# A change to a kernel

A Trainium2 kernel in Tile for eight cores. Each change is traced through the code before it is run; then its result is given, and at the end why.

## The inputs

From the reference program:

~~~python
D_MODEL = 1024
BATCH = 1
SEQ = 512
DEPTH = 2
GRID_W = 64
CTX_LEN = 256
N_MIXERS = 2
RET_HEADS = 4
RET_QK_DIM = D_MODEL // RET_HEADS
RET_V_DIM = 2 * D_MODEL // RET_HEADS
RET_CHUNK = 128
ROPE_BASE = 10000.0
NA_HEADS = 16
NA_HEAD_DIM = D_MODEL // NA_HEADS
NA_MAX_KH = 8
NA_KW = 16
FFN_DIM = 2816
CONV_W = 3
NORM_EPS = 1e-6
kernel_name = "hybrid_retention_natten_convffn_dit"
_drawn_inputs = setup_float32
def setup_float32(seed: int = 0) -> dict:
    key = jax.random.key(0)
    ks = jax.random.split(key, 24)
    f32 = jnp.float32
    n_ret = (DEPTH + 1) // 2
    n_na = DEPTH // 2
    kh = min(NA_MAX_KH, SEQ // GRID_W)
    nrm = lambda k, shape, fan_in: jax.random.normal(k, shape, f32) * fan_in ** -0.5
    hk = RET_HEADS * RET_QK_DIM
    hv = RET_HEADS * RET_V_DIM
    dlog0 = jnp.asarray(np.log(-np.log(1.0 - 2.0 ** (-5.0 - np.arange(RET_HEADS)))).astype(np.float32))
    return {
        "x": jax.random.normal(ks[0], (BATCH, SEQ, D_MODEL), f32),
        "c": jax.random.normal(ks[1], (BATCH, D_MODEL), f32),
        "ctx": jax.random.normal(ks[2], (BATCH, CTX_LEN, D_MODEL), f32),
        "c_ctx": jax.random.normal(ks[3], (D_MODEL,), f32),
        "ada_w": nrm(ks[4], (DEPTH, D_MODEL, 6 * D_MODEL), D_MODEL),
        "ada_b": 0.02 * jax.random.normal(ks[5], (DEPTH, 6 * D_MODEL), f32),
        "norm1_w": 1.0 + 0.02 * jax.random.normal(ks[6], (DEPTH, D_MODEL), f32),
        "norm2_w": 1.0 + 0.02 * jax.random.normal(ks[7], (DEPTH, D_MODEL), f32),
        "ret_w_in": nrm(ks[8], (n_ret, D_MODEL, 2 * hk + 2 * hv), D_MODEL),
        "ret_decay_fwd": dlog0[None] + 0.01 * jax.random.normal(ks[9], (n_ret, RET_HEADS), f32),
        "ret_decay_bwd": dlog0[None] + 0.01 * jax.random.normal(ks[10], (n_ret, RET_HEADS), f32),
        "ret_w_out": nrm(ks[11], (n_ret, hv, D_MODEL), hv),
        "na_w_qkv": nrm(ks[12], (n_na, D_MODEL, 3 * D_MODEL), D_MODEL),
        "na_rpb": 0.02 * jax.random.normal(ks[13], (n_na, NA_HEADS, 2 * kh - 1, 2 * NA_KW - 1), f32),
        "na_w_out": nrm(ks[14], (n_na, D_MODEL, D_MODEL), D_MODEL),
        "ffn_w_up": nrm(ks[15], (DEPTH, D_MODEL, 2 * FFN_DIM), D_MODEL),
        "ffn_conv_w": nrm(ks[16], (DEPTH, CONV_W, 2 * FFN_DIM), CONV_W),
        "ffn_conv_b": 0.02 * jax.random.normal(ks[17], (DEPTH, 2 * FFN_DIM), f32),
        "ffn_w_down": nrm(ks[18], (DEPTH, FFN_DIM, D_MODEL), FFN_DIM),
        "final_norm_w": 1.0 + 0.02 * jax.random.normal(ks[19], (D_MODEL,), f32),
    }
def setup_float32(seed=0):
    import zlib
    import numpy as np
    out = dict(_drawn_inputs(seed))
    spreads = {}
    factors = {'norm1_w': 2.852,
     'norm2_w': 3.109,
     'na_rpb': 49.229,
     'ffn_conv_b': 3.662,
     'final_norm_w': 7.915}
    for name, (base, spread) in spreads.items():
        noise = np.random.default_rng([zlib.crc32(name.encode()), seed]).standard_normal(out[name].shape)
        drawn = base * np.exp(spread * noise) if base else spread * noise
        out[name] = __import__('jax').numpy.asarray(drawn.astype(out[name].dtype))
    for name, factor in factors.items():
        out[name] = (out[name] * factor).astype(out[name].dtype)
    return out
def setup_inputs():
    return {k: jnp.asarray(v).astype(jnp.bfloat16) for k, v in setup_float32(0).items()}
~~~

## The kernel

This version passes the check below. Parts that the changes do not touch are left out, as marked.

~~~python
from collections import deque
from contextlib import ExitStack
import ml_dtypes
import numpy as np
import concourse.bass as bass
from concourse import mybir
from concourse.libnrt import PhysicalAddress, get_dma_mask_from_physical, logical_to_physical_core_id
BF = mybir.dt.bfloat16
F32 = mybir.dt.float32
ALU = mybir.AluOpType
ACT = mybir.ActivationFunctionType
AX = mybir.AxisListType
EPS = 1e-6
ALL = [list(range(8))]
WM = [128, 128, 96]
NWROW = [0, 2, 1, 3]
KOFF = [0, 64, 192, 256]
NVAR = [0, 1, 1, 2]
def input_shard_spec():
    return {
        "ret_decay_fwd": (None, ("core_a", "core_b")),
        "ret_decay_bwd": (None, ("core_a", "core_b")),
    }
def _consts():
# ... lines 25 to 39 left out
    pair64 = (p[:, None] % 64 == p[None, :] % 64).astype(np.float32)
    pair32 = (p[:, None] % 32 == p[None, :] % 32).astype(np.float32)
# ... lines 42 to 63 left out
    return cb, mk, cf32, np.tile(rope, (4, 1))
def kernel(tc, ins, outs):
    nc = tc.nc
    V, S, G, PE = nc.vector, nc.scalar, nc.gpsimd, nc.tensor
# ... lines 68 to 73 left out
    scr = nc.dram_tensor("rpb_scr", [2, 8, 64, 8], BF)
    gscr = nc.dram_tensor("gate_scr", [6, 1024], F32)
    def ld(o, i):
        return nc.sync.dma_start(out=o, in_=i)
    def after(d, i):
        tc.add_manual_dep(d.ins, i.ins.name, mybir.DependencyInfo(
            mybir.DependencyClass.Sync, mybir.DependencyReason.DATA), reason="pace loads")
        return d
    pend = deque()
    bulk = []
    def pace(i, n=1):
        for _ in range(n):
            if pend:
                d = after(pend.popleft()(), i)
                if len(bulk) > 1:
                    after(d, bulk[-2])
                bulk.append(d)
    es = ExitStack()
    with es:
        K = es.enter_context(tc.sbuf_pool(name="keep", bufs=1))
        W = es.enter_context(tc.sbuf_pool(name="wts", bufs=1))
        PS = es.enter_context(tc.psum_pool(name="ps", bufs=1))
        def mmp(nm="mm"):
            return PS.tile([128, 512], F32, name=nm, tag="mm", bufs=5)
        def tpp(shape, dt=BF, nm="tp"):
            return PS.tile(shape, dt, name=nm, tag="tp", bufs=2)
        def warm(p, n):
            for _ in range(n):
                PE.matmul(p[:, 0:512], ident, masks[:, 0:512], start=True, stop=True)
        def smp(shape, nm="sm"):
            return PS.tile(shape, F32, name=nm, tag="sm", bufs=1)
        cb = K.tile([128, 416], BF, name="cb")
        pairb = K.tile([128, 256], BF, name="pairb")
        ident, ropep, bperm, bsel = cb[:, 0:128], cb[:, 128:256], cb[:, 256:384], cb[:, 384:416]
        cf = K.tile([128, 6], F32, name="cf")
        sq32 = K.tile([128, 384], F32, name="sq32")
        off, cfw, cbw, mhalf = cf[:, 0:1], cf[:, 1:3], cf[:, 3:5], cf[:, 5:6]
        id32, pair64, pair32 = sq32[:, 0:128], sq32[:, 128:256], sq32[:, 256:384]
        nwT = K.tile([128, 32], F32, name="nwT")
        cwT = K.tile([128, 6, 8], F32, name="cwT")
        gs1 = K.tile([128, 8, 4], F32, name="gs1")
        gs2 = K.tile([128, 8, 20], F32, name="gs2")
        Am = [K.tile([128, 8, 2], F32, name=f"Am{i}") for i in range(4)]
        Bm = [K.tile([128, 8, 2], F32, name=f"Bm{i}") for i in range(4)]
        GL = K.tile([128, 4, 512], F32, name="GL")
        GC = K.tile([128, 2, 256], F32, name="GC")
        wf = K.tile([128, 512], BF, name="wf")
        bias = K.tile([128, 2, 3, 256], BF, name="bias")
        xl = K.tile([128, 512], BF, name="xl")
        xc = K.tile([128, 256], BF, name="xc")
        onesb = K.tile([128, 1], BF, name="onesb")
        ssl_g = K.tile([64, 8], F32, name="ssl_g")
        ssc_g = K.tile([32, 8], F32, name="ssc_g")
        gol_g = [K.tile([128, 8, 64], BF, name=f"gol_g{f}") for f in range(2)]
        goc_g = K.tile([128, 8, 2, 32], BF, name="goc_g")
        hgl = K.tile([128, 4, 8, 128], BF, name="hgl")
        hgc = K.tile([128, 8, 256], BF, name="hgc")
        act_l = [K.tile([128, 8, 64], BF, name=f"act_l{m}") for m in range(3)]
        act_c = [K.tile([128, 8, 32], BF, name=f"act_c{m}") for m in range(3)]
        ol_g = K.tile([128, 8, 64], BF, name="ol_g")
        hgc4 = hgc[:].rearrange("p R (k t) -> p R k t", k=8)
        def hl(k):
            return hgl[:, k // 2, :, (k % 2) * 64:(k % 2) * 64 + 64]
        ada = W.tile([128, 2, 8, 768], BF, name="ada", tag="slotB")
        w_in = W.tile([128, 8, 3, 256], BF, name="w_in", tag="slotD")
        wout0 = W.tile([128, 16, 1024], BF, name="wout0", tag="slotA1")
        up0 = W.tile([128, 8, 2, 352], BF, name="up0", tag="up")
        qkv = W.tile([128, 8, 3, 128], BF, name="qkv")
        shared = [t[:] for t in (gs1, gs2, ssl_g, ssc_g, *gol_g, goc_g, hgl, hgc, *act_l, *act_c, ol_g)]
        cc = es.enter_context(tc.collective(replica_groups=ALL, shared_outs=shared, sems=38))
        nsem = [0]
        def bcast(o, i, repeat=None, rearrange=None):
            s = cc.sems[nsem[0]]
            nsem[0] += 1
            inc = cc.remote_dma_broadcast_einops(o, i, remote_sem=s, repeat=repeat, rearrange=rearrange)
            cc.wait_inc(s, inc, acquire=[o])
        P1 = ExitStack()
        E = P1.enter_context(tc.sbuf_pool(name="early", bufs=1))
        hT = [E.tile([128, 768], BF, name=f"hT{k}") for k in range(8)]
        adA = E.tile([4, 128], BF, name="adA")
        adB = E.tile([8, 128], BF, name="adB")
        cw = E.tile([8, 704], BF, name="cw")
        masks = K.tile([128, 768], BF, name="masks")
        rp = E.tile([30, 31], BF, name="rp")
        nw = E.tile([32, 128], BF, name="nw")
        dlog = E.tile([128, 2], BF, name="dlog")
        gr = E.tile([128, 6, 8], F32, name="gr")
        grT = E.tile([48, 128], F32, name="grT")
        m1 = E.tile([128, 4], F32, name="m1")
        m2 = E.tile([128, 20], F32, name="m2")
        wsb = E.tile([31, 2, 8, 8], BF, name="wsb")
        zt = E.tile([17, 128], BF, name="zt")
        V.memset(onesb[:], 1.0)
        V.memset(zt[:], 0.0)
        scv = E.tile([128, 8, 4], BF, name="scv")
        Dl = E.tile([128, 896], BF, name="Dl")
        Dc = E.tile([128, 384], BF, name="Dc")
        Cl = E.tile([128, 2, 512], BF, name="Cl")
        rr = K.tile([128, 8], F32, name="rr")
        cvec = E.tile([128, 2, 8], BF, name="cvec")
# ... lines 174 to 179 left out
        for t in range(6):
            xx = W.tile([128, 1024], BF, name=f"x{t}", tag=f"slotC{t}")
# ... lines 182 to 195 left out
        rof = E.tile([128, 144], F32, name="rof")
# ... lines 197 to 199 left out
        MS = ExitStack()
        MS.enter_context(tc.manual_schedule(engines={mybir.EngineType.DVE, mybir.EngineType.PE, mybir.EngineType.Activation, mybir.EngineType.Pool}))
        dummy = K.tile([128, 1], F32, name="dummy")
        S.activation(dummy[:], onesb[:], ACT.Exp)
        th = E.tile([128, 2, 8], F32, name="th")
# ... lines 205 to 207 left out
        slo = scv[:, :, 2:4].rearrange("p k v -> p v k")
        V.tensor_scalar(shi, th[:], 0.5, None, ALU.mult)
        V.scalar_tensor_tensor(slo, th[:], 0.5, shi, ALU.mult, ALU.subtract)
        def mk_ab(i, sh, sc):
            r = NWROW[i] * 8
            V.scalar_tensor_tensor(Am[i][:], sc, 1.0, nwT[:, r:r + 8].unsqueeze(2).broadcast_to([128, 8, 2]), ALU.add, ALU.mult)
            V.tensor_copy(Bm[i][:], sh)
        last_ev = [None, None]
        ss0 = E.tile([128, 6], F32, name="ss0")
        ms0 = E.tile([128, 6], F32, name="ms0")
        rs0 = E.tile([128, 6], F32, name="rs0")
        junk = E.tile([128, 1024], BF, name="junk", tag="pt4")
        junk2 = E.tile([128, 1024], BF, name="junk2", tag="sgl")
        dgs = {}
        def stats(pr):
            t = 2 * pr
            S.activation(junk[:], xt[t][:], ACT.Square, accum_out=ss0[:, t:t + 1])
            t += 1
            if pr == 2:
                S.activation(junk[:], xt[t][:], ACT.Square, accum_out=ss0[:, t:t + 1])
            else:
                V.tensor_tensor_reduce(junk2[:], xt[t][:], xt[t][:], 1.0, 0.0, ALU.mult, ALU.add, ss0[:, t:t + 1])
            a = slice(2 * pr, 2 * pr + 2)
            V.tensor_scalar(ms0[:, a], ss0[:, a], 1.0 / 1024, EPS, ALU.mult, ALU.add)
            G.tensor_tensor(rs0[:, a], ms0[:, a], mhalf.broadcast_to([128, 2]), ALU.pow)
        def diags(pr):
            for t in (2 * pr, 2 * pr + 1):
                d = E.tile([128, 128], BF, name="dg", bufs=4)
                V.tensor_scalar(d[:], ident, rs0[:, t:t + 1], None, ALU.mult)
                dgs[t] = d
        def evac(pr):
            v = 0 if pr < 2 else 1
            for k2 in range(4):
                ps = mmp()
                for kk in range(2):
                    k = 2 * k2 + kk
                    for u in range(2):
                        t = 2 * pr + u
                        PE.matmul(ps[:, kk * 256 + u * 128:kk * 256 + u * 128 + 128], xt[t][:, k * 128:(k + 1) * 128], dgs[t][:],
                                  start=True, stop=True)
                for kk in range(2):
                    k = 2 * k2 + kk
                    o, i = hT[k][:, pr * 256:(pr + 1) * 256], ps[:, kk * 256:(kk + 1) * 256]
                    if k2 % 2 == 0:
                        last_ev[0] = V.tensor_scalar(o, i, Am[0][:, k, v:v + 1], Bm[0][:, k, v:v + 1], ALU.mult, ALU.add)
                    else:
                        last_ev[1] = S.activation(o, i, ACT.Identity, scale=Am[0][:, k, v:v + 1], bias=Bm[0][:, k, v:v + 1])
        def ada_tile(ps, l, j):
            for k in range(8):
                PE.matmul(ps, ada[:, l, k, j * 128:(j + 1) * 128], scv[:, k, :], start=(k == 0), stop=False)
            if j < 2:
                b, n, i = adA, 4, l * 2 + j
            else:
                b, n, i = adB, 8, (l * 2 + j - 2 if j < 4 else 4 + 2 * l + j - 4)
            return PE.matmul(ps, b[:], bsel[0:n, 4 * i:4 * i + 4], start=False, stop=True)
        def fold(o, ps, n):
            return V.tensor_reduce(o.rearrange("p (j v) -> p j v", v=2), ps.rearrange("p (j s v) -> p j v s", s=2, v=2), AX.X, ALU.add)
        stats(0)
        pa = smp([128, 8])
        for j in range(2):
            ada_tile(pa[:, 4 * j:4 * j + 4], 0, j)
# ... lines 269 to 271 left out
        TI = []
        for i in range(2):
            T1 = E.tile([128, 448], F32, name="T1", bufs=2)
            G.iota(T1[:].rearrange("p (a b) -> p a b", b=8), [[1, 56], [64, 8]], base=-48 + 56 * i, channel_multiplier=0,
                   allow_small_or_imprecise_dtypes=True)
            TI.append(T1)
        Tc = E.tile([128, 384], F32, name="Tc", tag="o2")
        G.iota(Tc[:], [[1, 384]], base=-128, channel_multiplier=-1, allow_small_or_imprecise_dtypes=True)
        pn = tpp([128, 32])
        PE.transpose(pn[:], nw[:], ident[0:32, 0:32])
# ... lines 282 to 299 left out
        for k in range(0, 16, 2):
            pend.append(lambda k=k: ld(wout0[:, k:k + 2], wo[:, k:k + 2]))
        def q_up(t, l):
            u = ins["ffn_w_up"][l].rearrange("(k p) n -> p k n", p=128)
            for h in range(2):
                pend.append(lambda h=h: ld(t[:, :, h], u[:, :, bass.ds(pid * 352 + h * 2816, 352)]))
        def q_down(tl, l, lo, hi, step=2):
            d = ins["ffn_w_down"][l].rearrange("(R f) n -> R f n", f=352)
            for i in range(lo, hi, step):
                m, R = i // 8, i % 8
                pend.append(lambda i=i, m=m, R=R: ld(tl(i, step)[0:WM[m]], d[R:R + step, m * 128:m * 128 + WM[m], :].rearrange("R p n -> p R n")))
        q_up(up0, 0)
        qv = ins["na_w_qkv"][0].rearrange("(k p) n -> p k n", p=128)
        wd0a = W.tile([128, 8, 1024], BF, name="wd0a", tag="slotA2")
# ... lines 314 to 322 left out
        for t, o in ((rco, 0), (rsi, 1)):
            G.tensor_tensor(t.rearrange("p (c r) -> p c r", r=8), rof[:, 8 * o:8 * o + 8].unsqueeze(1).broadcast_to([128, 64, 8]),
                            rof[:, 16 + 64 * o:80 + 64 * o].unsqueeze(2).broadcast_to([128, 64, 8]), ALU.mult)
        def decay_scalars():
            nl = E.tile([128, 2], F32, name="nl")
            S.activation(nl[:], dlog[:], ACT.Exp)
            lfb = E.tile([128, 2], F32, name="lfb")
            V.tensor_scalar(lfb[:], nl[:], -1.0, None, ALU.mult)
            bfw = E.tile([128, 2], F32, name="bfw")
            bbw = E.tile([128, 2], F32, name="bbw")
            bo = E.tile([128, 2], F32, name="bo")
            V.tensor_scalar(bfw[:], cfw, lfb[:, 0:1], None, ALU.mult)
            V.tensor_scalar(bbw[:], cbw, lfb[:, 1:2], None, ALU.mult)
            V.tensor_scalar(bo[:, 0:1], off, lfb[:, 0:1], None, ALU.mult)
            V.tensor_scalar(bo[:, 1:2], off, nl[:, 1:2], None, ALU.mult)
            return nl, lfb, bfw, bbw, bo
        def two_sided(dst, t, n, o):
            a = E.tile([128, 512], F32, name="da", tag="ga")
            b = E.tile([128, 512], F32, name="db", tag="gb")
            if o:
                V.tensor_scalar(a[:, 0:n], t[:, 0:n], lfb[:, 0:1], bo[:, 0:1], ALU.mult, ALU.add)
                V.tensor_scalar(b[:, 0:n], t[:, 0:n], nl[:, 1:2], bo[:, 1:2], ALU.mult, ALU.add)
            else:
                V.tensor_scalar(a[:, 0:n], t[:, 0:n], lfb[:, 0:1], None, ALU.mult)
                V.tensor_scalar(b[:, 0:n], t[:, 0:n], nl[:, 1:2], None, ALU.mult)
            V.tensor_tensor(a[:, 0:n], a[:, 0:n], b[:, 0:n], ALU.min)
            S.activation(dst, a[:, 0:n], ACT.Exp)
        def cross(jb):
            a = E.tile([128, 512], F32, name="da", tag="ga")
            b = E.tile([128, 512], F32, name="db", tag="gb")
            S.activation(a[:], Ti[:], ACT.Exp, scale=lfb[:, 0:1], bias=bfw[:, jb:jb + 1])
            S.activation(b[:], Ti[:], ACT.Exp, scale=nl[:, 1:2], bias=bbw[:, jb:jb + 1])
            V.tensor_tensor(Cl[:, jb], a[:], b[:], ALU.add)
        qk = [W.tile([128, 768], BF, name=f"qk{m}", tag=f"slotC{m}") for m in range(2)]
        qkt = hgl[:].rearrange("p a R t -> p (a R t)")
        def qk_part(m, p, c, h):
            for k in range(8):
                i = PE.matmul(p, w_in[:, k, 0, m * 128:(m + 1) * 128], hT[k][:, c:h], start=(k == 0), stop=(k == 7))
            return i
        def qk_mm(m, n):
# ... lines 363 to 375 left out
            pc = mmp()
            pace(i, n)
            raw = E.tile([128, 512], BF, name="raw", bufs=2)
            S.activation(raw[:], pl[:], ACT.Identity)
            qk_part(m, pc[:, 0:256], 512, 768)
            S.activation(qk[m][:, 512:768], pc[:, 0:256], ACT.Identity)
            return pl, raw
        def rope_of(m, pl, raw):
            pr = mmp()
            PE.matmul(pr[:], ropep, raw[:], start=True, stop=True)
            t1 = E.tile([128, 512], F32, name="t1", tag="ga")
            t2 = E.tile([128, 512], F32, name="t2", tag="gb")
            V.tensor_tensor(t1[:], pl[:], rco, ALU.mult)
            V.tensor_tensor(t2[:], pr[:], rsi, ALU.mult)
            V.tensor_tensor(qk[m][:, 0:512], t1[:], t2[:], ALU.add)
        vt = E.tile([128, 6, 256], BF, name="vt")
        def v_mm(t):
            pv = mmp()
            for k in range(8):
                i = PE.matmul(pv[:, 0:256], hT[k][:, t * 128:(t + 1) * 128], w_in[:, k, 1], start=(k == 0), stop=(k == 7))
            S.activation(vt[:, t], pv[:, 0:256], ACT.Identity)
            if t < 4:
                pace(i, 1 + t // 3)
        def small_loads():
            def gl(o, i):
                return after(gld(out=o, in_=i), gs1_sent)
# ... lines 402 to 412 left out
            for h in range(2):
                gl(wf[h * 64:(h + 1) * 64], ins["final_norm_w"][h * 512:(h + 1) * 512].unsqueeze(0).broadcast_to([64, 512]))
        Ti = E.tile([128, 512], F32, name="Ti", tag="pt4")
        G.iota(Ti[:].rearrange("p (a b) -> p a b", b=8), [[1, 64], [64, 8]], base=0, channel_multiplier=0,
               allow_small_or_imprecise_dtypes=True)
        scal = []
        prev = qk_mm(0, 2)
        nl, lfb, bfw, bbw, bo = scal
        two_sided(Dl[:, 0:448], TI[0], 448, True)
        two_sided(Dl[:, 448:896], TI[1], 448, True)
        cur = qk_mm(1, 2)
        rope_of(0, *prev)
# ... lines 425 to 433 left out
        cc.wait_inc(qs, 32, acquire=[qkt[:, 0:1536]])
        pa2 = smp([128, 40])
        mods = [(0, 2), (0, 3), (1, 0), (1, 1), (1, 2), (1, 3), (0, 4), (0, 5), (1, 4), (1, 5)]
        todo = [lambda: cross(0), lambda: cross(1), lambda: two_sided(Dc[:], Tc, 384, False), lambda: None, lambda: None]
        for t in range(1, 6):
            v_mm(t)
# ... lines 440 to 451 left out
        wd0b = W.tile([128, 12, 1024], BF, name="wd0b", tag="slotB")
        q_down(lambda i, n: wd0b[:, i - 8:i - 8 + n], 0, 8, 20)
        PT2 = [W.tile([128, 2, 512], BF, name=f"PT{i}", tag=f"slotC{4 + i}") for i in range(2)]
        PT2.append(E.tile([128, 2, 512], BF, name="PT4", tag="pt4"))
        PT = [PT2[i // 2][:, i % 2] for i in range(6)]
        PTc = E.tile([128, 2, 256], BF, name="PTc")
        sgl = E.tile([128, 2, 512], BF, name="sgl", tag="sgl")
        sgc = E.tile([128, 2, 256], BF, name="sgc")
        QD, KD = (qk[0][:], qkt[:, 0:768]), (qk[1][:], qkt[:, 768:1536])
        def scores(jb):
            ps = mmp()
            for d in range(2):
                i = PE.matmul(ps[:], KD[d][:, jb * 128:(jb + 1) * 128], QD[d][:, 0:512], start=(d == 0), stop=(d == 1))
            D = Dl[:, 384 - 128 * jb:896 - 128 * jb] if jb < 4 else Cl[:, jb - 4]
            V.scalar_tensor_tensor(PT[jb], ps[:], 0.0625, D, ALU.mult, ALU.mult)
            return i
        def gate(m, o, c0, c1):
            pl = mmp()
            for k in range(8):
                i = PE.matmul(pl[:, 0:c1 - c0], w_in[:, k, 2, m * 128:(m + 1) * 128], hT[k][:, c0:c1], start=(k == 0), stop=(k == 7))
            S.activation(o[:, m], pl[:, 0:c1 - c0], ACT.Silu)
            return i
# ... lines 474 to 480 left out
        for i, o in ((1, 0), (2, 4), (3, 8)):
            t = K.tile([128, 16, 2], F32, name=f"adt{i}")
            V.tensor_copy(t[:].rearrange("p (R j) v -> p R j v", j=2), gs2[:, :, o:o + 4].rearrange("p R (j v) -> p R j v", v=2))
            mk_ab(i, t[:, 0:8], t[:, 8:16])
        for i, o, v in ((0, 12, 0), (1, 12, 0), (2, 16, 0), (3, 16, 0), (4, 12, 1), (5, 12, 1)):
            V.tensor_copy(gr[:, i].rearrange("p (R j) -> p R j", j=2),
                          gs2[:, 4 * (i % 2):4 * (i % 2) + 4, o:o + 4].rearrange("p R (j v) -> p R j v", v=2)[:, :, :, v])
        def gate_loads(gates, i=None):
            for t, row, g in gates:
                n = 512 if row < 4 else 256
                q = 1024 // n
                p = 128 // q
                for a in range(q):
                    d = nc.sync.dma_start(out=t[a * p:(a + 1) * p, g], in_=gscr[row, a * n:(a + 1) * n].unsqueeze(0).broadcast_to([p, n]))
                    if i is not None:
                        after(d, i)
        go = [E.tile([128, 512], BF, name=f"go{f}", tag="ga" if f == 0 else "gb") for f in range(2)]
        o2 = E.tile([128, 2, 768], BF, name="o2", tag="o2")
        pss = smp([64, 16])
        sss = E.tile([64, 16], F32, name="sss")
        for ft in range(2):
            pl = mmp()
            for jb in range(6):
                i = PE.matmul(pl[:], vt[:, jb, ft * 128:(ft + 1) * 128], PT[jb], start=(jb == 0), stop=(jb == 5))
            V.tensor_tensor(go[ft][:], pl[:], sgl[:, ft], ALU.mult)
            S.activation(o2[:, ft, 0:512], pl[:], ACT.Square)
            bcast(gol_g[ft][:], go[ft][:], rearrange="R p (S t) -> S p R t")
            if ft == 0:
                pg = tpp([48, 128], F32)
                PE.transpose(pg[:], gr[:].rearrange("p a b -> p (a b)"), id32)
# ... lines 511 to 517 left out
        def ctx_scores(jb):
            ps = mmp()
            for d in range(2):
                PE.matmul(ps[:, 0:256], KD[d][:, 512 + jb * 128:512 + (jb + 1) * 128], QD[d][:, 512:768], start=(d == 0), stop=(d == 1))
            V.scalar_tensor_tensor(PTc[:, jb], ps[:, 0:256], 0.0625, Dc[:, 128 - 128 * jb:384 - 128 * jb], ALU.mult, ALU.mult)
        ctx_scores(0)
        ctx_scores(1)
        wp = mmp()
        warm(wp, 2)
        for r in range(8):
            for ft in range(2):
                PE.matmul(pss[:, r:r + 1], o2[:, ft, r * 64:(r + 1) * 64], onesb[:], start=(ft == 0), stop=(ft == 1))
        V.tensor_copy(sss[:, 0:8], pss[:, 0:8])
        bcast(ssl_g[:], sss[:, 0:8], rearrange="R p S -> S p R")
        pace(cc.last_trigger, 2)
        for m in range(2):
            gate(m, sgc, 512, 768)
        goc = E.tile([128, 2, 256], BF, name="goc")
        for ft in range(2):
            pc = mmp()
            for jb in range(2):
                PE.matmul(pc[:, 0:256], vt[:, 4 + jb, ft * 128:(ft + 1) * 128], PTc[:, jb], start=(jb == 0), stop=(jb == 1))
            V.tensor_tensor(goc[:, ft], pc[:, 0:256], sgc[:, ft], ALU.mult)
            S.activation(o2[:, ft, 512:768], pc[:, 0:256], ACT.Square)
        bcast(goc_g[:], goc[:], rearrange="R p f (S t) -> S p R f t")
        for h in range(2):
            V.tensor_copy(cwT[:, 3 * h:3 * h + 2], pcw[:, 3 * h:3 * h + 2])
            V.tensor_copy(cwT[0:96, 3 * h + 2], pcw[0:96, 3 * h + 2])
        def send_ssc():
            for r in range(8):
                for ft in range(2):
                    PE.matmul(pss[0:32, 8 + r:9 + r], o2[:, ft, 512 + r * 32:512 + (r + 1) * 32], onesb[:], start=(ft == 0), stop=(ft == 1))
            V.tensor_copy(sss[0:32, 8:16], pss[0:32, 8:16])
            bcast(ssc_g[:], sss[0:32, 8:16], rearrange="R p S -> S p R")
        send_ssc()
        P1.close()
        X = es.enter_context(tc.sbuf_pool(name="xst", bufs=1, reuse_waits="tile"))
        yl = X.tile([128, 512], F32, name="yl")
        yc = X.tile([128, 256], F32, name="yc")
        x1l = X.tile([128, 512], F32, name="x1l", tag="xl", bufs=2)
        x1c = X.tile([128, 256], F32, name="x1c", tag="xc", bufs=2)
        sqs = [K.tile([128, 2], F32, name=f"sq{i}") for i in range(8)]
        jkl = K.tile([128, 512], BF, name="jkl")
        LAT = (0, 512, 64, 2, pair64, "l")
        CTX = (1, 256, 32, 4, pair32, "c")
        wd0c = [W.tile([128, 1024], BF, name=f"wd0c{i}", tag=f"slotC{i}") for i in range(4)]
        q_down(lambda i, n: wd0c[i - 20][:].unsqueeze(1), 0, 20, 24, 1)
        def wd0(i):
            return wd0a[:, i] if i < 8 else wd0b[:, i - 8] if i < 20 else wd0c[i - 20][:]
        for j in range(3):
            pend.append(lambda j=j: ld(qkv[:, :, j], qv[:, :, bass.ds(pid * 128 + j * 1024, 128)]))
        naout = W.tile([128, 8, 1024], BF, name="naout", tag="slotD")
        nov = ins["na_w_out"][0].rearrange("(k p) n -> p k n", p=128)
        for k in range(0, 8, 2):
            pend.append(lambda k=k: ld(naout[:, k:k + 2], nov[:, k:k + 2]))
        def parts(st):
            return [slice(0, 320), slice(320, 512)] if st[0] == 0 else [slice(0, 256)]
        def add_sq(st, o, y, x, sq):
            for c in parts(st):
                V.tensor_tensor(o[:, c], y[:, c], x[:, c], ALU.add)
            for s, c in enumerate(parts(st)):
                if s == 0:
                    S.activation(jkl[:, c], o[:, c], ACT.Square, accum_out=sq[:, 0:1])
                else:
                    V.tensor_tensor_reduce(jkl[:, c], o[:, c], o[:, c], 1.0, 0.0, ALU.mult, ALU.add, sq[:, 1:2])
        def op_rstd(st, g):
            i = st[0]
            pd = smp([128, 8])
            PE.matmul(pd[:], (pair64[0:64], pair32[0:32])[i], g[:], start=True, stop=True)
            ts = X.tile([128, 4], F32, name=f"ts{i}")
            V.tensor_reduce(ts[:], pd[:].rearrange("p (h v) -> p h v", v=2), AX.X, ALU.add)
            V.tensor_scalar(ts[:], ts[:], 1.0 / 512, EPS, ALU.mult, ALU.add)
            G.tensor_tensor(rr[:, 4 * i:4 * i + 4], ts[:], mhalf.broadcast_to([128, 4]), ALU.pow)
        def op_mm(st, h, p, npace):
            i, w, nt, q, _, _ = st
            for kk in range(4):
                R, ft = 2 * h + kk % 2, kk // 2
                for c in range(q):
                    lhs = gol_g[ft][:, R] if i == 0 else goc_g[:, R, ft]
                    mm = PE.matmul(p[c * nt:(c + 1) * nt, 0:w], lhs, wout0[:, 2 * R + ft, c * w:(c + 1) * w],
                                   start=(kk == 0), stop=(kk == 3), tile_position=(0, nt * c))
            pace(mm, npace)
        def op_acc(st, h, p, y, G1, x0, x1, sq):
            i, w, nt, q, _, _ = st
            r = rr[:, 4 * i + h:4 * i + h + 1]
            if h == 0:
                V.tensor_scalar(y[:], p[:, 0:w], r, None, ALU.mult)
            elif h < 3:
                V.scalar_tensor_tensor(y[:], p[:, 0:w], r, y[:], ALU.mult, ALU.add)
            if h == 2:
                V.tensor_tensor(y[:], y[:], G1, ALU.mult)
                V.tensor_tensor(x1[:], y[:], x0[:], ALU.add)
            if h == 3:
                for c in parts(st):
                    V.scalar_tensor_tensor(y[:, c], p[:, c], r, G1[:, c], ALU.mult, ALU.mult)
                add_sq(st, x1, y, x1, sq)
        def resid(st, py, Gx, x, sq):
            _, w, _, _, _, nm = st
            t = X.tile([128, w], F32, name="rt" + nm, tag="rt" + nm)
            xn = X.tile([128, w], F32, name="x" + nm, tag="x" + nm, bufs=2)
            for c in parts(st):
                V.tensor_tensor(t[:, c], py[:, c], Gx[:, c], ALU.mult)
            add_sq(st, xn, t, x, sq)
            return xn
        def rstd(st, sq, wp=None, wn=(0, 0, 0)):
            _, _, _, _, pair, nm = st
            p = smp([128, 1])
            ns = len(parts(st))
            for s in range(ns):
                warm(wp, wn[s])
                PE.matmul(p[:], pair, sq[:, s:s + 1], start=(s == 0), stop=(s == ns - 1))
            warm(wp, wn[2])
            ms = X.tile([128, 1], F32, name="ms" + nm, tag="ms" + nm)
            V.tensor_scalar(ms[:], p[:], 1.0 / 1024, EPS, ALU.mult, ALU.add)
            rs = X.tile([128, 1], F32, name="rs" + nm, tag="rs" + nm)
            G.tensor_tensor(rs[:], ms[:], mhalf, ALU.pow)
            return rs
        def send_norm(st, x, rs, i, hook=None):
            v, n, nt, q, _, nm = st
            nb = n // 128
            dg = X.tile([128, 128], F32, name="dg" + nm, tag="dg" + nm)
            V.tensor_scalar(dg[:], id32, rs[:], None, ALU.mult)
            if hook:
                hook()
            pts = [tpp([128, nb // 2, 128], F32) for _ in range(2)]
            for b in range(nb):
                PE.matmul(pts[b % 2][:, b // 2], x[:, b * 128:(b + 1) * 128], dg[:], start=True, stop=True)
            ng, nk = (4, 2) if v == 0 else (2, 4)
            for g in range(ng):
                hs = X.tile([128, nk, nt], BF, name=f"hs{nm}{g}", tag=f"hs{nm}{g}")
                for kk in range(nk):
                    k = g * nk + kk
                    b, part = k % nb, k // nb
                    src = pts[b % 2][:, b // 2, part * nt:(part + 1) * nt]
                    if b % 2 == 0:
                        V.tensor_scalar(hs[:, kk], src, Am[i][:, k, v:v + 1], Bm[i][:, k, v:v + 1], ALU.mult, ALU.add)
                    else:
                        S.activation(hs[:, kk], src, ACT.Identity, scale=Am[i][:, k, v:v + 1], bias=Bm[i][:, k, v:v + 1])
                dst = hgl[:, g] if v == 0 else hgc[:, :, g * 128:(g + 1) * 128]
                bcast(dst, hs[:].rearrange("p k t -> p (k t)"), repeat="R p f -> S p R f")
        warm(wp, 6)
        op_rstd(LAT, ssl_g)
        pl4 = [mmp() for _ in range(4)]
        for h in range(4):
            op_mm(LAT, h, pl4[h], 1)
            op_acc(LAT, h, pl4[h], yl, GL[:, 0], xl, x1l, sqs[0])
        pc4 = [mmp() for _ in range(4)]
        op_mm(CTX, 0, pc4[0], 1)
        op_mm(CTX, 1, pc4[1], 0)
        rs = rstd(LAT, sqs[0], pc4[2], (4, 1, 0))
        op_mm(CTX, 2, pc4[2], 0)
        op_rstd(CTX, ssc_g)
        warm(pc4[3], 2)
        send_norm(LAT, x1l, rs, 1)
        op_mm(CTX, 3, pc4[3], 0)
        for h in range(4):
            op_acc(CTX, h, pc4[h], yc, GC[:, 0], xc, x1c, sqs[1])
        def up_pair(up, m, pls, js=range(4)):
            for j in js if m == 0 else (0,):
                for h in range(2):
                    for k in (2 * j, 2 * j + 1) if m == 0 else range(8):
                        i = PE.matmul(pls[h][0:WM[m]], up[:, k, h, m * 128:m * 128 + WM[m]], hl(k), start=(k == 0), stop=(k == 7))
            return i
        pls = [mmp(), mmp()]
        warm(pls[0], 5)
        up_pair(up0, 0, pls, (0, 1))
        rs = rstd(CTX, sqs[1])
        up_i = up_pair(up0, 0, pls, (2, 3))
        send_norm(CTX, x1c, rs, 1)
        def up_lat_post(T, l, m, pls):
            wm = WM[m]
            ts = []
            for h in range(2):
                cwv = cwT[0:wm, 3 * h + m]
                t = T.tile([128, 512], F32, name=f"cv{h}", bufs=2)
                S.activation(t[0:wm], pls[h][0:wm], ACT.Identity, scale=cwv[:, 3 * l + 1:3 * l + 2], bias=cwv[:, 6 + l:7 + l])
                ts.append(t)
            tb = T.tile([128, 512], BF, name="tb", bufs=2)
            def tap(h, d0, d1, s0, j, o=None):
                o = o or ts[h]
                cwv = cwT[0:wm, 3 * h + m]
                V.scalar_tensor_tensor(o[0:wm, d0:d1], pls[h][0:wm, s0:s0 + d1 - d0], cwv[:, 3 * l + j:3 * l + j + 1],
                                       ts[h][0:wm, d0:d1], ALU.mult, ALU.add)
            def left(h):
                tap(h, 1, 8, 504, 0)
                tap(h, 8, 512, 0, 0)
            def right(h):
                o = tb if h else None
                tap(h, 0, 504, 8, 2, o)
                tap(h, 504, 511, 1, 2, o)
# ... lines 708 to 711 left out
            else:
                left(1)
                right(0)
            G.tensor_copy(tb[0:wm, 511:512], ts[1][0:wm, 511:512])
            right(1)
            sa = T.tile([128, 512], BF, name="sa", bufs=2)
            S.activation(sa[0:wm], ts[0][0:wm], ACT.Silu)
            a = T.tile([128, 512], BF, name=f"act{m}")
            V.tensor_tensor(a[0:wm], sa[0:wm], tb[0:wm], ALU.mult)
            bcast(act_l[m][0:wm], a[0:wm], rearrange="R p (S t) -> S p R t")
        def up_ctx_mm(up, m):
            wm = WM[m]
            pc = mmp()
            for h in range(2):
                for k in range(8):
                    i = PE.matmul(pc[0:wm, h * 256:(h + 1) * 256], up[:, k, h, m * 128:m * 128 + wm], hgc4[:, :, k, :], start=(k == 0), stop=(k == 7))
            return pc, i
        def up_ctx_a(T, l, m, pc):
            wm = WM[m]
            t = T.tile([128, 2, 256], F32, name="cvc", bufs=2)
            for h in range(2):
                cwv = cwT[0:wm, 3 * h + m]
                S.activation(t[0:wm, h], pc[0:wm, h * 256:(h + 1) * 256], ACT.Identity, scale=cwv[:, 3 * l + 1:3 * l + 2], bias=cwv[:, 6 + l:7 + l])
            return t
        def up_ctx_b(l, m, pc, t, h):
            wm = WM[m]
            cwv = cwT[0:wm, 3 * h + m]
            for d0, d1, s0, j in ((1, 256, 0, 0), (0, 255, 1, 2)):
                V.scalar_tensor_tensor(t[0:wm, h, d0:d1], pc[0:wm, h * 256 + s0:h * 256 + s0 + 255], cwv[:, 3 * l + j:3 * l + j + 1],
                                       t[0:wm, h, d0:d1], ALU.mult, ALU.add)
        def up_ctx_post2(T, m, t):
            wm = WM[m]
            sa = T.tile([128, 256], BF, name="sac", bufs=2)
            S.activation(sa[0:wm], t[0:wm, 0], ACT.Silu)
            a = T.tile([128, 256], BF, name=f"actc{m}")
            V.tensor_tensor(a[0:wm], sa[0:wm], t[0:wm, 1], ALU.mult)
            bcast(act_c[m][0:wm], a[0:wm], rearrange="R p (S t) -> S p R t")
        def up_ctx_post(T, l, m, pc):
            t = up_ctx_a(T, l, m, pc)
            for h in range(2):
                up_ctx_b(l, m, pc, t, h)
            up_ctx_post2(T, m, t)
        def down(st, wd, acts, p, ms=(0, 1, 2)):
            i, w, nt, q, _, _ = st
            for m in ms:
                wm = WM[m]
                for R in range(8):
                    for c in range(q):
                        mm = PE.matmul(p[c * nt:(c + 1) * nt, 0:w], acts[m][0:wm, R], wd(m * 8 + R)[0:wm, c * w:(c + 1) * w],
                                       start=(m == 0 and R == 0), stop=(m == 2 and R == 7), tile_position=(0, nt * c))
                if i == 0:
                    pace(mm, 1)
            return p
        for h in range(2):
            for v in range(3):
                G.tensor_tensor(bias[:, h, v], bias[:, h, v], masks[:, v * 256:(v + 1) * 256], ALU.add)
        FX = ExitStack()
        T = FX.enter_context(tc.sbuf_pool(name="ffn0", bufs=1, reuse_waits="tile"))
        for m in range(3):
            if m:
                pls = [mmp(), mmp()]
                up_i = up_pair(up0, m, pls)
            pace(up_i, 3)
            if m == 1:
                gate_loads(((GL, 1, 1), (GC, 5, 1), (GL, 2, 2), (GL, 3, 3)), up_i)
            up_lat_post(T, 0, m, pls)
        pc0, up_i = up_ctx_mm(up0, 0)
        py = mmp()
        down(LAT, wd0, act_l, py, (0, 1))
        pc1, up_i = up_ctx_mm(up0, 1)
        up_ctx_post(T, 0, 0, pc0)
        down(LAT, wd0, act_l, py, (2,))
        up_ctx_post(T, 0, 1, pc1)
        x2l = resid(LAT, py, GL[:, 1], x1l, sqs[2])
        pc2, up_i = up_ctx_mm(up0, 2)
        up1 = W.tile([128, 8, 2, 352], BF, name="up1", tag="up")
        q_up(up1, 1)
        pace(up_i, 2)
        pyc = mmp()
        rs = rstd(LAT, sqs[2], pyc, (1, 1, 5))
        t2 = up_ctx_a(T, 0, 2, pc2)
        send_norm(LAT, x2l, rs, 2, lambda: up_ctx_b(0, 2, pc2, t2, 0))
        up_ctx_b(0, 2, pc2, t2, 1)
        up_ctx_post2(T, 2, t2)
        wd1a = W.tile([128, 16, 1024], BF, name="wd1a", tag="slotA1")
        q_down(lambda i, n: wd1a[:, i:i + n], 1, 0, 16)
        wd1b = W.tile([128, 8, 1024], BF, name="wd1b", tag="slotA2")
        q_down(lambda i, n: wd1b[:, i - 16:i - 16 + n], 1, 16, 24)
        def wd1(i):
            return wd1a[:, i] if i < 16 else wd1b[:, i - 16]
        FX.close()
        AX_ = ExitStack()
        T = AX_.enter_context(tc.sbuf_pool(name="att", bufs=1, reuse_waits="tile"))
        S.activation(dummy[:], onesb[:], ACT.Exp)
        qT = T.tile([128, 512], BF, name="qT")
        kT = T.tile([128, 768], BF, name="kT")
        vT = T.tile([128, 768], BF, name="vT")
        def proj(j, lat, p=None, k0=0, k1=8, n=0):
            p = p or mmp()
            w = 512 if lat else 256
            for k in range(k0, k1):
                i = PE.matmul(p[:, 0:w], qkv[:, k, j], hl(k) if lat else hgc4[:, :, k, :], start=(k == 0), stop=(k == 7))
            pace(i, n)
            return p[:, 0:w]
        down(CTX, wd0, act_c, pyc, (0, 1))
        pqk = [mmp(), mmp()]
        warm(pqk[0], 3)
        for j in range(4):
            for a in range(2):
                proj(a, True, pqk[a], 2 * j, 2 * j + 2, n=(1 if j == 2 else 0))
            if j == 1:
                down(CTX, wd0, act_c, pyc, (2,))
        x2c = resid(CTX, pyc, GC[:, 1], x1c, sqs[3])
        S.activation(qT[:], pqk[0][:], ACT.Identity, scale=0.125)
        pv = mmp()
        proj(2, True, pv, 0, 5)
        rs = rstd(CTX, sqs[3])
        proj(2, True, pv, 5, 8)
        send_norm(CTX, x2c, rs, 2)
        V.tensor_copy(kT[:, 0:512], pqk[1][:])
        S.activation(vT[:, 0:512], pv[:], ACT.Identity)
        vv = T.tile([128, 9, 128], BF, name="vv")
        VOFF = [64 * c for c in range(7)] + [512, 640]
        def vtrans(c0, c1):
            ptv = tpp([128, c1 - c0, 128])
            for c in range(c0, c1):
                i = PE.transpose(ptv[:, c - c0], vT[:, VOFF[c]:VOFF[c] + 128], ident)
            V.tensor_copy(vv[:, c0:c1], ptv[:])
            pace(i, 3 if c0 == 0 else 1)
        pkc = mmp()
        warm(pkc, 4)
        vtrans(0, 7)
        warm(pkc, 2)
        proj(1, False, pkc)
        V.tensor_copy(kT[:, 512:768], pkc[:, 0:256])
        pvc = mmp()
        proj(2, False, pvc, 0, 4)
        oT = T.tile([128, 512], BF, name="oT")
        po = smp([128, 512])
        units = [(b, h) for b in range(4) for h in range(2)]
        soft = {}
        AW = (1, 2, 2, 1, 0, 0, 0, 0, 0, 0, 0, 0)
        def att_scores(u, ps):
            b, h = units[u]
            hs = slice(64 * h, 64 * h + 64)
            qs = qT[hs, b * 128:(b + 1) * 128]
            PE.matmul(ps[:, 0:256], bperm, bias[:, h, NVAR[b]], start=True, stop=False)
            PE.matmul(ps[:, 0:256], qs, kT[hs, KOFF[b]:KOFF[b] + 256], start=False, stop=True)
            i = PE.matmul(ps[:, 256:512], qs, kT[hs, 512:768], start=True, stop=True)
            pace(i)
            soft[u] = ps
        def att_max(u):
            ps = soft[u]
            nm = T.tile([128, 1], F32, name="nm", bufs=3)
            V.tensor_reduce(nm[:], ps[:], AX.X, ALU.max, negate=True)
            pe = T.tile([128, 512], BF, name="pe", bufs=3)
            sm = T.tile([128, 1], F32, name="smx", bufs=3)
            S.activation(pe[:], ps[:], ACT.Exp, bias=nm[:], accum_out=sm[:])
            soft[u] = (pe, sm)
        def att_norm(u):
            pe, sm = soft[u]
            rc = T.tile([128, 1], F32, name="rc", bufs=3)
            V.reciprocal(rc[:], sm[:])
            pn2 = T.tile([128, 512], BF, name="pn2", bufs=3)
            V.tensor_scalar(pn2[:], pe[:], rc[:], None, ALU.mult)
            soft[u] = pn2
        def att_trans(u):
            pn2 = soft[u]
            ptp = tpp([128, 4, 128])
            for i in range(4):
                PE.transpose(ptp[:, i], pn2[:, i * 128:(i + 1) * 128], ident)
            soft[u] = ptp
        def att_copy(u):
            pts = T.tile([128, 4, 128], BF, name="pts", bufs=3)
            if u in (1, 6, 7):
                V.tensor_copy(pts[:], soft[u][:])
            else:
                S.activation(pts[:], soft[u][:], ACT.Identity)
            soft[u] = pts
        def att_pv(u):
            pts = soft.pop(u)
            b, h = units[u]
            hs = slice(64 * h, 64 * h + 64)
            c0 = KOFF[b] // 64
            for i, c in enumerate((c0, c0 + 2, 7, 8)):
                PE.matmul(po[hs, b * 128:(b + 1) * 128], vv[:, c, hs], pts[:, i], start=(i == 0), stop=(i == 3))
        def oT_copy(b):
            V.tensor_copy(oT[:, b * 128:(b + 1) * 128], po[:, b * 128:(b + 1) * 128])
        att_scores(0, mmp())
        proj(2, False, pvc, 4, 8)
        S.activation(vT[:, 512:768], pvc[:, 0:256], ACT.Identity)
        ps = mmp()
        for i in range(12):
# ... lines 905 to 919 left out
            if 0 <= i - 4 < 8:
                att_pv(i - 4)
            warm(ps, AW[i])
        oT_copy(3)
        S.activation(dummy[:], onesb[:], ACT.Silu)
        bcast(ol_g[:], oT[:], rearrange="R p (S t) -> S p R t")
        py = ps
        warm(py, 8)
        for R in range(8):
            for nh in range(2):
                mm = PE.matmul(py[nh * 64:(nh + 1) * 64, :], ol_g[:, R], naout[:, R, nh * 512:(nh + 1) * 512], start=(R == 0), stop=(R == 7))
        pace(mm, 99)
        AX_.close()
        x3l = resid(LAT, py, GL[:, 2], x2l, sqs[4])
        pls = [mmp(), mmp()]
        rs = rstd(LAT, sqs[4], pls[0], (6, 1, 5))
        send_norm(LAT, x3l, rs, 3)
        warm(pls[0], 8)
        FX = ExitStack()
        T = FX.enter_context(tc.sbuf_pool(name="ffn1", bufs=1, reuse_waits="tile"))
        for m in range(3):
# ... lines 941 to 943 left out
            up_lat_post(T, 1, m, pls)
        py = down(LAT, wd1, act_l, mmp())
        x4l = resid(LAT, py, GL[:, 3], x3l, sqs[5])
        FX.close()
        rs = rstd(LAT, sqs[5])
        fin = X.tile([128, 512], BF, name="fin")
        fgs = []
# ... lines 951 to 974 left out
~~~

## The check

Each version is built for the chip and then run in the instruction-level simulator with its race detector on. The run must end, and the outputs must be finite and agree with the reference within bounds. A version can fail by a data race, a semaphore race, a deadlock, NaN or inf, wrong values, a read of memory that it has not written, or a refusal by the build. The simulator fills memory that was never written with NaN and refuses most reads of bytes that still belong to an earlier tile. Tile gives a tile its slot at its first write; tiles of one tag take their slots in the order in which the code first writes them, while other ready work may be reordered; a deadlock over slots is found when the kernel is built.

## Change 1, to the kernel above

~~~diff
--- before.py
+++ after.py
@@ -549,6 +549,29 @@
                     PE.matmul(pss[0:32, 8 + r:9 + r], o2[:, ft, 512 + r * 32:512 + (r + 1) * 32], onesb[:], start=(ft == 0), stop=(ft == 1))
             V.tensor_copy(sss[0:32, 8:16], pss[0:32, 8:16])
             bcast(ssc_g[:], sss[0:32, 8:16], rearrange="R p S -> S p R")
+        LAT = (0, 512, 64, 2, pair64, "l")
+        CTX = (1, 256, 32, 4, pair32, "c")
+        def op_rstd(st, g):
+            i = st[0]
+            pd = smp([128, 8])
+            PE.matmul(pd[:], (pair64[0:64], pair32[0:32])[i], g[:], start=True, stop=True)
+            ts = K.tile([128, 4], F32, name=f"ts{i}")
+            V.tensor_reduce(ts[:], pd[:].rearrange("p (h v) -> p h v", v=2), AX.X, ALU.add)
+            V.tensor_scalar(ts[:], ts[:], 1.0 / 512, EPS, ALU.mult, ALU.add)
+            G.tensor_tensor(rr[:, 4 * i:4 * i + 4], ts[:], mhalf.broadcast_to([128, 4]), ALU.pow)
+        def op_mm(st, h, p, npace):
+            i, w, nt, q, _, _ = st
+            for kk in range(4):
+                R, ft = 2 * h + kk % 2, kk // 2
+                for c in range(q):
+                    lhs = gol_g[ft][:, R] if i == 0 else goc_g[:, R, ft]
+                    mm = PE.matmul(p[c * nt:(c + 1) * nt, 0:w], lhs, wout0[:, 2 * R + ft, c * w:(c + 1) * w],
+                                   start=(kk == 0), stop=(kk == 3), tile_position=(0, nt * c))
+            pace(mm, npace)
+        pl4 = [mmp() for _ in range(4)]
+        op_mm(LAT, 0, pl4[0], 1)
+        op_rstd(LAT, ssl_g)
+        op_mm(LAT, 1, pl4[1], 1)
         send_ssc()
         P1.close()
         X = es.enter_context(tc.sbuf_pool(name="xst", bufs=1, reuse_waits="tile"))
@@ -558,8 +581,6 @@
         x1c = X.tile([128, 256], F32, name="x1c", tag="xc", bufs=2)
         sqs = [K.tile([128, 2], F32, name=f"sq{i}") for i in range(8)]
         jkl = K.tile([128, 512], BF, name="jkl")
-        LAT = (0, 512, 64, 2, pair64, "l")
-        CTX = (1, 256, 32, 4, pair32, "c")
         wd0c = [W.tile([128, 1024], BF, name=f"wd0c{i}", tag=f"slotC{i}") for i in range(4)]
         q_down(lambda i, n: wd0c[i - 20][:].unsqueeze(1), 0, 20, 24, 1)
         def wd0(i):
@@ -580,28 +601,14 @@
                     S.activation(jkl[:, c], o[:, c], ACT.Square, accum_out=sq[:, 0:1])
                 else:
                     V.tensor_tensor_reduce(jkl[:, c], o[:, c], o[:, c], 1.0, 0.0, ALU.mult, ALU.add, sq[:, 1:2])
-        def op_rstd(st, g):
-            i = st[0]
-            pd = smp([128, 8])
-            PE.matmul(pd[:], (pair64[0:64], pair32[0:32])[i], g[:], start=True, stop=True)
-            ts = X.tile([128, 4], F32, name=f"ts{i}")
-            V.tensor_reduce(ts[:], pd[:].rearrange("p (h v) -> p h v", v=2), AX.X, ALU.add)
-            V.tensor_scalar(ts[:], ts[:], 1.0 / 512, EPS, ALU.mult, ALU.add)
-            G.tensor_tensor(rr[:, 4 * i:4 * i + 4], ts[:], mhalf.broadcast_to([128, 4]), ALU.pow)
-        def op_mm(st, h, p, npace):
-            i, w, nt, q, _, _ = st
-            for kk in range(4):
-                R, ft = 2 * h + kk % 2, kk // 2
-                for c in range(q):
-                    lhs = gol_g[ft][:, R] if i == 0 else goc_g[:, R, ft]
-                    mm = PE.matmul(p[c * nt:(c + 1) * nt, 0:w], lhs, wout0[:, 2 * R + ft, c * w:(c + 1) * w],
-                                   start=(kk == 0), stop=(kk == 3), tile_position=(0, nt * c))
-            pace(mm, npace)
         def op_acc(st, h, p, y, G1, x0, x1, sq):
             i, w, nt, q, _, _ = st
             r = rr[:, 4 * i + h:4 * i + h + 1]
             if h == 0:
-                V.tensor_scalar(y[:], p[:, 0:w], r, None, ALU.mult)
+                if i == 0:
+                    S.activation(y[:], p[:, 0:w], ACT.Identity, scale=r)
+                else:
+                    V.tensor_scalar(y[:], p[:, 0:w], r, None, ALU.mult)
             elif h < 3:
                 V.scalar_tensor_tensor(y[:], p[:, 0:w], r, y[:], ALU.mult, ALU.add)
             if h == 2:
@@ -655,11 +662,9 @@
                         S.activation(hs[:, kk], src, ACT.Identity, scale=Am[i][:, k, v:v + 1], bias=Bm[i][:, k, v:v + 1])
                 dst = hgl[:, g] if v == 0 else hgc[:, :, g * 128:(g + 1) * 128]
                 bcast(dst, hs[:].rearrange("p k t -> p (k t)"), repeat="R p f -> S p R f")
-        warm(wp, 6)
-        op_rstd(LAT, ssl_g)
-        pl4 = [mmp() for _ in range(4)]
         for h in range(4):
-            op_mm(LAT, h, pl4[h], 1)
+            if h > 1:
+                op_mm(LAT, h, pl4[h], 1)
             op_acc(LAT, h, pl4[h], yl, GL[:, 0], xl, x1l, sqs[0])
         pc4 = [mmp() for _ in range(4)]
         op_mm(CTX, 0, pc4[0], 1)
~~~

### Trace

1. The diff in order.
- Hunk 1 (before `send_ssc()`): defines `LAT`, `CTX`, `op_rstd` and `op_mm` there. It issues `op_mm(LAT, 0, pl4[0], 1)`, `op_rstd(LAT, ssl_g)` and `op_mm(LAT, 1, pl4[1], 1)` before the call `send_ssc()`. `ts` moves from pool `X` to `K`. Touched: PSUM tag "mm" (5 slots), PSUM tag "sm" (1 slot), `gol_g`, `ssl_g`, `wout0`, `rr`, and two pops of `pend`.
- Hunk 2: removes the old `LAT` and `CTX`.
- Hunk 3: removes the old `op_rstd` and `op_mm`. In `op_acc`, LAT with h == 0 becomes `S.activation(y[:], p[:, 0:w], ACT.Identity, scale=r)`.
- Hunk 4: removes `warm(wp, 6)`, the old `op_rstd(LAT, ssl_g)` and the old `pl4`. The loop issues `op_mm` only for h > 1.

2. Names and lifetimes. `op_rstd` uses `pair64`, `pair32`, `rr`, `mhalf`, `smp` and `K`, all made earlier. Pool `X` opens only after `P1.close()`, so `ts` could not have stayed in `X`. In `K` it holds 4 fp32 per partition under `ts0` and again under `ts1`, and each name is made once. `op_mm` uses `gol_g`, `goc_g`, `wout0` and `pace`, all defined. `LAT` and `CTX` are still visible to the later helpers, since all of this is one function body. No name fault.

3. Does the moved `op_mm` read gathered bytes that have arrived? For h = 0 it takes R = 0, 1, 0, 1 with ft = 0, 0, 1, 1, reading `gol_g[0]` and `gol_g[1]`. Each was filled by `bcast(gol_g[ft][:], go[ft][:], ...)`, whose last line is `cc.wait_inc(s, inc, acquire=[o])`. Both calls precede the new code. `ssl_g` has the same wait in `bcast(ssl_g[:], sss[:, 0:8], ...)`. None of those three sends needs another core's `ssc_g`, so waiting for them before sending `ssc_g` makes no cycle between cores. Closed by the acquire in `bcast`.

4. `wout0`: h = 0 reads blocks 0 to 3 and h = 1 reads blocks 4 to 7. The eight loads enter `pend` two blocks at a time, ahead of `up0` and `wd0b`. Printed pops before this point include `v_mm(1)` and `v_mm(2)` with one each, `v_mm(3)` with two and `pace(cc.last_trigger, 2)`. The two `qk_mm(..., 2)` calls pass 2 into a partly left-out body that shows `pace(i, n)`. Those make ten if each pops, so all eight `wout0` loads are out. The two pops now moved earlier come off the same FIFO. Whether `pend` could be empty there depends on left-out lines and is not settled here.

5. Tag "mm", 5 slots. `wp` has its first write in `warm(wp, 2)`, and with `warm(wp, 6)` gone that is its last use as well. After it the two `gate` tiles for `sgc` and the two `pc` tiles take slots, each evacuated by an activation or a multiply before the new matmuls in program order. `pl4[0]` and `pl4[1]` are then first written; the other two get slots later, at their own first writes. `pl4[0]` and `pl4[1]` are held until the `op_acc` calls, and between them only `send_ssc` adds PE work, which takes no "mm" slot. At most four LAT tiles are live in five slots. No shortage.

6. The new activation: `r` is `rr[:, 0:1]`, fp32 [128, 1]. The Trainium skill's ScalarE page gives scale as an immediate or a per-partition [128, 1] pointer, and lets the input lie in PSUM. The output `yl` is fp32 in SBUF. Identity of scale times p is the old product. `rr[:, 0:4]` is written by the Pool `pow` in `op_rstd`, earlier in the code, and Tile supplies that dependency. Legal, and the value matches.

7. Tag "sm", 1 slot: `return PS.tile(shape, F32, name=nm, tag="sm", bufs=1)`. Which tile holds the slot when the new code comes? `pss = smp([64, 16])` is first written by the r = 0 matmul of `PE.matmul(pss[:, r:r + 1], o2[:, ft, ...], onesb[:], ...)`, and columns 0:8 are read by `V.tensor_copy(sss[:, 0:8], pss[:, 0:8])`. Is that the last use of `pss`? No. The body of `send_ssc` writes `pss[0:32, 8 + r:9 + r]` for r = 0 to 7 (columns 8 to 15), then runs `V.tensor_copy(sss[0:32, 8:16], pss[0:32, 8:16])`. Only its definition stands above the inserted code. The call comes after it.

8. Order by hand on PE after the change:
 - `op_mm(LAT, 0)`: 8 matmuls into `pl4[0]` (4 kk times 2 column blocks).
 - `op_rstd(LAT, ssl_g)`: one matmul into `pd`, the first write of a new "sm" tile.
 - `op_mm(LAT, 1)`: 8 matmuls into `pl4[1]`.
 - `send_ssc()`: 16 matmuls into `pss`, columns 8 to 15.

 `pd` needs the only "sm" slot, so it must wait until `pss` is released. A tile's release depends on all of its accessors, which include those 16 matmuls and the `sss[0:32, 8:16]` copy. They stand behind `pd`'s matmul.

9. Could the `send_ssc` matmuls be moved ahead of `pd`'s? They are ready work: `o2[:, ft, 512:768]` is already written and they do not read `pd`. But `MS.enter_context(tc.manual_schedule(engines={mybir.EngineType.DVE, mybir.EngineType.PE, ...}))` covers PE and DVE, and no printed line between it and this place closes `MS`. By that name and list, PE keeps program order, so the 16 matmuls cannot pass the blocked `pd` matmul. DVE has the same shape: the `tensor_reduce` of `pd` stands ahead of the copy out of `pss`. The cycle is: `pd` waits for the release of `pss`, the release waits for `send_ssc`'s matmuls, and those wait behind `pd` on PE.

10. Does the earlier code have this pattern? There `op_rstd` ran after `send_ssc()`, so every access of `pss` preceded `pd`. `rstd` and `op_rstd(CTX, ...)` also come later, each "sm" tile finished before the next is first written. The change alone places a new "sm" tile inside the life of `pss`. Could `pd` merely overwrite `pss` instead, giving wrong values? No: it is a separate tile of the tag, and Tile gives no slot before release.

11. Weighing. Steps 2, 3, 5 and 6 close, and step 4 leaves only the depth of `pend` open. The fault in steps 7 to 9 does not depend on timing: one slot, an old tile with later uses, and a first write ahead of them on an engine with fixed order. A slot deadlock is found when the kernel is built, so it should be met before any data question. The forecast is a deadlock at `pd`'s first write in the moved `op_rstd(LAT, ssl_g)`. The remaining doubt is that the scheduler might still let the ready `pss` matmuls go first.

Verdict before the run: it deadlocks (chance of passing: 5 in 100).

### Result

The version deadlocked.

~~~text
concourse.bass_interp.DeadlockException: Deadlock detected!
Tile sm_1137 (needed by I-1138, InstMatmult from kernel.py::557) is waiting for a slot of tag 'sm' (without tag= or offset=, a tile's tag is its name) of pool 'ps' (bufs=1); all of that tag's slots are held by sm_1014.
If the tiles on a line above must be live at the same time, raise bufs= for their tag or give some of them another tag.
Core 0, ins I-1140, InstTensorReduce from kernel.py::559 deadlocked waiting for instruction I-1138, InstMatmult from kernel.py::557 to complete in instruction I-1140
Core 0, ins I-1141, InstTensorScalarPtr from kernel.py::560 deadlocked waiting for instruction I-1140, InstTensorReduce from kernel.py::559 to complete in instruction I-1141
Core 0, ins I-1142, InstTensorTensor from kernel.py::561 deadlocked waiting for instruction I-1141, InstTensorScalarPtr from kernel.py::560 to complete in instruction I-1142
Core 0, ins I-1143, InstMatmult from kernel.py::568 deadlocked waiting for instruction I-1138, InstMatmult from kernel.py::557 to start in instruction I-1143
Core 0, ins I-1144, InstMatmult from kernel.py::568 deadlocked waiting for instruction I-1143, InstMatmult from kernel.py::568 to start in instruction I-1144
Core 0, ins I-1145, InstMatmult from kernel.py::568 deadlocked waiting for instruction I-1144, InstMatmult from kernel.py::568 to start in instruction I-1145
Core 0, ins I-1147, InstMatmult from kernel.py::568 deadlocked waiting for instruction I
~~~

## Trying a fix

Steps 7 to 9 already found this fault. `sm_1137` is `pd`, first written by I-1138 at line 557; `sm_1014` is `pss`, still owed the matmuls and copy of `send_ssc()`. The repair tried here parts `pd` from that one "sm" slot; tag "tp" keeps the early `op_rstd`.

~~~diff
--- before.py
+++ after.py
@@ -554,5 +554,5 @@
         def op_rstd(st, g):
             i = st[0]
-            pd = smp([128, 8])
+            pd = tpp([128, 8], F32)
             PE.matmul(pd[:], (pair64[0:64], pair32[0:32])[i], g[:], start=True, stop=True)
             ts = K.tile([128, 4], F32, name=f"ts{i}")
~~~

`pss` keeps "sm" while `pd` takes a "tp" slot, so `send_ssc()` no longer stands behind its own slot. The tags still total eight banks: 5, 2 and 1. The printed last reads of `pcw` precede `pd`, and no earlier "tp" tile is named afterwards; `send_norm` takes its two only after `tensor_reduce` has read `pd`. Left-out users of "tp", the depth of `pend` and the small growth of `K` remain modest risks. Chance of passing: 88 in 100.

The patched version passed the check.

The pass confirms that a "tp" slot for `pd` ends the slot cycle and that the check finds no second fault behind it; it was not run on a chip. That `pcw` and other left-out tiles leave "tp" free was a guess at left-out lines. The patch cures the fault for the check and keeps every moved call, but both `op_rstd` calls now share "tp". Calling `send_ssc()` before `op_rstd(LAT, ssl_g)` is another mend, untried, giving up the early `op_rstd`.

## Why change 1 failed

The rule is that Tile releases a slot only after all accesses of the tile that holds it, and the listed engines keep program order. With `bufs=1`, the build therefore deadlocks when an access that the old tile still has to make depends on the new tile's first write or stands behind it on such an engine. Here the matmuls of `send_ssc()` stood behind `pd`'s matmul on PE. In the passing kernel `send_ssc()` ran before `op_rstd(LAT, ssl_g)`, so no access of `pss` stood behind it.

On a chip. The build stops while the instructions are being ordered, so no program exists and nothing reaches a chip.

The trace in hindsight. The forecast was right. Steps 7 to 9 decided it and hold. Recounted, the 8 matmuls per LAT `op_mm`, the 16 in `send_ssc`, the ten pops and the five "mm" slots hold too.

Step 9 leaned on the name `manual_schedule` and on no printed line closing `MS`. The result settles that doubt, for later matmuls waited for the blocked one to start. Step 4's count partly rests on the left-out part of `qk_mm`; the patched version, with the same `op_mm` placement, shows no fault there in the check.

To carry over. When a change moves the first write of a tile to a place where every slot of its tag may be held, as with one slot, list every later use of the tiles that hold them, including uses inside helper functions called afterwards. At least one of those tiles must be able to finish without the new write and without anything that waits behind it.
